# A change to a kernel

A Trainium2 kernel in Tile. Each change is traced through the code before it is run; then its result is given, and at the end why.

## The inputs

From the reference program:

~~~python
D_MODEL = 2048
BATCH = 1
SEQ = 256
DEPTH = 2
DEC_BATCH = 8
DEC_SEQ = 1
PAST_LEN = 2048
PAGE_SIZE = 128
N_EVEN = (DEPTH + 1) // 2
N_ODD = DEPTH // 2
MIX_HALF = D_MODEL // 2
RET_HEADS = 4
RET_DK = MIX_HALF // RET_HEADS
RET_CHUNK = 128
HG_HEADS = 8
HG_DK = MIX_HALF // HG_HEADS
HG_DV = MIX_HALF // HG_HEADS
HG_CHUNK = 64
S5_GROUP = 16
S5_GROUPS = D_MODEL // S5_GROUP
S5_STATE = 64
D_FF = -(-8 * D_MODEL // (3 * 256)) * 256
ROPE_BASE = 10000.0
EPS = 1e-6
kernel_name = "retention_hgrn2_s5_hybrid_step"
~~~

The reference program's inputs, by name, type and shape:

~~~text
x_prompt: float32 [1, 256, 2048]
x_sample: float32 [8, 1, 2048]
state_ret: float32 [1, 8, 4, 256, 256]
state_hgrn: float32 [1, 8, 8, 128, 128]
state_s5_re: float32 [1, 8, 128, 64]
state_s5_im: float32 [1, 8, 128, 64]
attn_norm_g: float32 [1, 2048]
w_in: float32 [1, 2048, 8192]
ret_gn_g: float32 [1, 1024]
hg_lb: float32 [3, 1024]
hg_gn_g: float32 [1, 1024]
w_out: float32 [1, 2048, 2048]
ssm_norm_g: float32 [1, 2048]
s5_lam_re: float32 [1, 128, 64]
s5_lam_im: float32 [1, 128, 64]
s5_log_dt: float32 [1, 128]
s5_b_re: float32 [1, 128, 64, 16]
s5_b_im: float32 [1, 128, 64, 16]
s5_c_re: float32 [1, 128, 16, 64]
s5_c_im: float32 [1, 128, 16, 64]
s5_d: float32 [1, 2048]
w_glu_a: float32 [1, 2048, 2048]
w_glu_b: float32 [1, 2048, 2048]
ffn_norm_g: float32 [2, 2048]
w_ffn_gate: float32 [2, 2048, 5632]
w_ffn_up: float32 [2, 2048, 5632]
w_ffn_down: float32 [2, 5632, 2048]
final_norm_g: float32 [2048]
~~~

## The kernel

This version passes the check below. Parts that the changes do not touch are left out, as marked.

~~~python
from contextlib import ExitStack
import numpy as np
import concourse.bacc as bacc
import concourse.bass as bass
import concourse.tile as tile
from concourse import mybir
from concourse.bass_utils import run_bass_kernel_spmd
F32 = mybir.dt.float32
F32R = mybir.dt.float32r
AF = mybir.ActivationFunctionType
OP = mybir.AluOpType
D = 2048
KT = 16
NP = 256
NS = 8
T = NP + NS
DFF = 5632
FT = DFF // 128
RH = 4
HH = 8
EPS = 1e-6
CHUNKS = ((0, 16), (16, 32), (32, 44))
KPERM = [0, 1, 2, 3, 4, 5, 8, 9, 10, 11, 12, 13, 14, 15, 6, 7]
C_MASK, C_KDEC, C_W = 0, 7 * 64, 7 * 64 + 8
P_G0, P_GF0, P_G1, P_GF1, P_GFIN, P_RGN, P_HGN, P_LB, P_W = 0, 16, 32, 48, 64, 80, 88, 96, 120
class Block:
    def __init__(self, evac, tag="acc", bufs=2):
        self.evac, self.tag, self.bufs = evac, tag, bufs
        self.done = self.total = 0
        self.acc = None
class Unit:
    def __init__(self, blk, ap, rhs):
        self.blk, self.ap, self.rhs = blk, ap, rhs
        self.nk = len(rhs)
        blk.total += self.nk
class Step:
    def __init__(self, ctx, tc):
        self.tc, self.nc = tc, tc.nc
        pool = lambda name, **kw: ctx.enter_context(tc.tile_pool(name=name, bufs=1, **kw))
# ... lines 40 to 44 left out
        self.mx = None
        self.units, self.order, self.active = [], [], []
        self.nd = self.nsp = 0
        self.extra = 0
        self.relief = 0
        self.every = 0
        self.acts = None
        self.hold = None
    def plan(self, segs):
        for u, a, b in segs:
            if a == 0:
                u.idx = len(self.units)
                self.units.append(u)
            self.order.append((u, a, b))
    def plan_blocks(self, blocks):
        for us in blocks:
            self.plan([(u, 0, u.nk) for u in us])
    def load(self, i):
        u = self.units[i]
        u.raw = self.wp.tile([128, 8, 128], F32, name="raw", bufs=4)[:, :u.nk]
        self.nc.sync.dma_start(u.raw, u.ap)
    def split(self, i):
        u = self.units[i]
        u.hi = self.wp.tile([128, 8, 128], F32R, name="whi", bufs=4)[:, :u.nk]
        u.lo = self.wp.tile([128, 8, 128], F32R, name="wlo", bufs=4)[:, :u.nk]
        self.nc.scalar.activation(u.hi, u.raw, AF.Copy)
        e = self.nc.vector
        if self.relief > 0:
            self.relief -= 1
            e = self.nc.gpsimd
        elif self.every and i % self.every == 0:
            e = self.nc.gpsimd
        e.tensor_sub(u.lo, u.raw, u.hi.bitcast(F32))
    def ahead(self, i):
        low = min([i] + [e[0].idx for e in self.order[:4] if not callable(e)])
        n = min(len(self.units), low + 4)
        m = min(len(self.units), low + 8)
        while self.nsp < min(i + 4, n) or self.nd < min(i + 8, m):
            if self.nd < min(self.nsp + 4, m):
                self.load(self.nd)
                self.nd += 1
            else:
                self.split(self.nsp)
                self.nsp += 1
    def stream(self):
        mm = self.nc.tensor.matmul
        while self.order:
            u = self.order.pop(0)
            if callable(u):
                u()
                continue
            u, a, b = u
            self.ahead(u.idx)
            k = u.blk
            if k.acc is None:
                k.acc = self.ps.tile([128, 512], F32, name=k.tag, bufs=k.bufs)[:, :T]
            for j in range(a, b):
                while u.rhs[j]() is None:
                    self.extra += 1
                    self.slot()
                h, l = u.rhs[j]()
                mm(k.acc, u.hi[:, j], h, start=k.done == 0, stop=False)
                mm(k.acc, u.hi[:, j], l, start=False, stop=False)
                k.done += 1
                mm(k.acc, u.lo[:, j], h, start=False, stop=k.done == k.total)
            if k.done == k.total:
                if self.hold is None:
                    k.evac(k.acc)
                else:
                    self.hold.append((k.evac, k.acc))
            self.slot()
    def slot(self):
        for g in list(self.active):
            if next(g, "end") == "end":
                self.active.remove(g)
    def drain(self):
        while self.active:
            self.slot()
    def phase(self):
        if self.mx is not None:
            self.mxs.close()
        self.mxs = ExitStack()
        self.mx = self.mxs.enter_context(self.tc.tile_pool(name=f"mx{len(self.units)}", bufs=1))
    def pt(self, tag="t", bufs=2):
        return self.ps.tile([128, 512], F32, name="p" + tag, bufs=bufs)
    def st(self, tag, bufs=1, w=T, dt=F32):
        return self.mx.tile([128, w], dt, name=tag, bufs=bufs)
    def act_set(self, name):
        if self.acts != name:
            self.nc.scalar.preload_act_table_set(name)
        self.acts = name
    def act(self, out, in_, func, **kw):
        if func in (AF.Ln, AF.Exp):
            self.act_set("natural_log_exp_and_others")
        else:
            self.acts = None
        self.nc.scalar.activation(out, in_, func, **kw)
    def rstd(self, out, sq, scale=1.0, w=T, tag=""):
        V = self.nc.vector
        t = self.st("lnt" + tag, 1)[:, :w]
        self.act(t, sq, AF.Ln, scale=scale, bias=self.eps)
        self.act(out, t, AF.Exp, scale=-0.5)
        yield
        V.scalar_tensor_tensor(t, out, -0.5 * scale, out, op0=OP.mult, op1=OP.mult)
        V.scalar_tensor_tensor(t, sq, EPS / scale, t, op0=OP.add, op1=OP.mult)
        yield
        V.scalar_tensor_tensor(out, t, 1.5, out, op0=OP.add, op1=OP.mult)
    def setup(self):
        per, nc = self.per, self.nc
        self.par = per.tile([128, P_W], F32, name="par")
        self.ident = per.tile([128, 128], F32, name="ident")
        self.xh = per.tile([128, KT, T], F32R, name="xh")
        self.xl = per.tile([128, KT, T], F32R, name="xl")
        self.a2h = per.tile([128, KT, T], F32R, name="a2h")
        self.a2l = per.tile([128, KT, T], F32R, name="a2l")
        self.R = per.tile([128, T], F32, name="R")
        self.onesD = per.tile([128, 128], F32, name="onesD")
        nc.vector.memset(self.onesD, 1.0 / D)
        self.eps = per.tile([128, 1], F32, name="eps")
        nc.vector.memset(self.eps, EPS)
        self.xmov = [(lambda kt=kt: (self.xh[:, kt], self.xl[:, kt])) for kt in range(KT)]
    def big(self):
        return self.per.tile([128, KT, T], F32, name="x")
    def operand(self, kt, g):
        gk = self.par[:, g + kt:g + kt + 1]
        self.nc.scalar.activation(self.xh[:, kt], self.x[:, kt], AF.Copy, scale=gk)
        self.nc.vector.scalar_tensor_tensor(self.xl[:, kt], self.x[:, kt], gk, self.xh[:, kt].bitcast(F32),
                                            op0=OP.mult, op1=OP.subtract)
    def square(self, kt, ss):
        if kt == 0:
            self.nc.scalar.activation(ss, self.x[:, kt], AF.Square)
        else:
            sq = self.st("sq", 2)
            self.nc.scalar.activation(sq, self.x[:, kt], AF.Square)
            self.nc.vector.tensor_add(ss, ss, sq)
    def token_rstd(self, ss):
        p = self.pt()
        self.nc.tensor.matmul(p[:, :T], self.onesD, ss, start=True, stop=True)
        yield from self.rstd(self.R, p[:, :T])
    def norm(self, ss):
        self.hold = []
        def run():
            yield from self.token_rstd(ss)
            held, self.hold = self.hold, None
            for f, acc in held:
                f(acc)
        self.active.append(run())
def layer0(S, I, O):
    nc, per, mx = S.nc, S.per, S.mx
    V, A, G, PE = nc.vector, nc.scalar, nc.gpsimd, nc.tensor
    big, operand, square, token_rstd, xmov = S.big, S.operand, S.square, S.token_rstd, S.xmov
    xh, xl, a2h, a2l, R, par, ident = S.xh, S.xl, S.a2h, S.a2l, S.R, S.par, S.ident
    S.x = x = big()
    cst = mx.tile([128, C_W], F32, name="cst")
    ones = {D: S.onesD}
    for n in (1, 256):
        ones[n] = mx.tile([128, 128], F32, name=f"ones{n}")
        V.memset(ones[n], 1.0 / n)
    warm = mx.tile([128, 1], F32, name="warm")
    V.memset(warm, 0.0)
    ready = set()
    amov = [(lambda kt=kt: (a2h[:, kt], a2l[:, kt]) if kt in ready else None) for kt in KPERM]
    cosR = mx.tile([128, T], F32, name="cosR")
    sinR = mx.tile([128, T], F32, name="sinR")
    lb = mx.tile([128, HH], F32, name="lb")
    lb1 = mx.tile([128, HH], F32, name="lb1")
    qz = mx.tile([128, 2, NS, 32], F32, name="qz")
    G.memset(qz, 0.0)
    def finish(kt, a, sg):
        V.tensor_mul(a, a, sg)
        A.activation(a2h[:, kt], a, AF.Copy)
        yield
        V.tensor_sub(a2l[:, kt], a, a2h[:, kt].bitcast(F32))
        ready.add(kt)
    def bcast_rows(v, n, name):
        d = S.dr.tile([128 * n, NS], F32, name=name + "d", bufs=2)
        for i in range(n):
            G.dma_start(d[128 * i:128 * i + 128], v[i][:, NP:T])
        vb = mx.tile([128, 2048], F32, name="vb", bufs=1)[:, :128 * n * NS].rearrange("p (v s) -> p v s", s=NS)
        G.dma_start(vb, bass.AP(tensor=d.tensor, offset=d.offset, ap=[[0, 128], [NS, 128 * n], [1, NS]]))
        return vb
    def qz_fill(t, q):
        for h in range(2):
            V.tensor_copy(qz[:, t, 4 * h:4 * h + 4, h:h + 1],
                          q[:, NP + 4 * h:NP + 4 * h + 4].rearrange("p (s o) -> p s o", o=1))
# ... lines 230 to 243 left out
    def ret_sample(h, H):
        st = {}
        def fetch(t, c):
            st[t, c] = mx.tile([128, 4, 256], F32, name="st", bufs=4)
            G.dma_start(st[t, c], I["sret"][h, t, :, 4 * c:4 * c + 4])
# ... lines 249 to 253 left out
        for _ in range(3):
# ... lines 255 to 257 left out
        def update(t, c):
            k, stc = H[f"kr{t}"], st[t, c]
            if c == 0:
                V.tensor_scalar(k[:, NP:], k[:, NP:], 1.0 / 16, None, op0=OP.mult)
            A.activation(stc, stc, AF.Copy, scale=gammas[h])
            for g in range(4):
                s = 4 * c + g
                V.scalar_tensor_tensor(stc[:, g], vb[:, :, s], k[:, NP + s:NP + s + 1], stc[:, g],
                                       op0=OP.mult, op1=OP.add)
        def read(t, c):
            for g in range(4):
                PE.matmul(p[32 * g:32 * g + 32, :256], qz[:, t, 4 * c + g], st[t, c][:, g], start=t == 0 and c == 0,
                          stop=t == 1 and c == 1, tile_position=(0, 32 * g))
            G.dma_start(O["o_sret"][h, t, :, 4 * c:4 * c + 4], st[t, c])
# ... lines 272 to 359 left out
    def hg_sample(h, H):
        st = mx.tile([128, NS, 128], F32, name="st", bufs=4)
# ... lines 362 to 365 left out
        for _ in range(3):
# ... lines 367 to 385 left out
    score = [mx.tile([128, 2, 128], F32, name=f"score{i}") for i in range(2)]
# ... lines 387 to 390 left out
    def hg_head(h, H):
# ... lines 392 to 398 left out
        P = {0: f[:, :NP]}
        def decay(l):
            Pv = P[l - 1].rearrange("p (b t) -> p b t", t=2)
            bc = lambda t: Pv[:, :, t:t + 1].to_broadcast([128, NP >> l, 1 << (l - 1)])
            kv, qv = halves(k, l - 1), halves(q, l - 1)
            V.tensor_mul(kv[:, :, 0, :], kv[:, :, 0, :], bc(1))
            V.tensor_mul(qv[:, :, 1, :], qv[:, :, 1, :], bc(0))
            off = NP - (NP >> (l - 1))
            P[l] = pw[:, off:off + (NP >> l)]
            V.tensor_mul(P[l], Pv[:, :, 0], Pv[:, :, 1])
# ... lines 409 to 421 left out
        at = 256
# ... lines 423 to 476 left out
    def in_block(b, evac):
        blk = Block(evac)
        return [Unit(blk, I["w_in"][b, :, 8 * i:8 * i + 8, :], xmov[8 * i:8 * i + 8]) for i in range(2)]
    def rot_first(H, n):
        def f(acc):
            H[n + "c"], H[n + "s"] = H["big"][:, 0], H["big"][:, 1]
            V.tensor_mul(H[n + "c"], acc, cosR)
            V.tensor_mul(H[n + "s"], acc, sinR)
        return f
    def rot_second(H, n):
        def f(acc):
            u1, u2 = H["big"][:, 2], H["big"][:, 3]
            V.tensor_mul(u1, acc, sinR)
            V.tensor_mul(u2, acc, cosR)
            i = 4 if n == "q" else 6
            r0, r1 = H["big"][:, i], H["big"][:, i + 1]
            V.tensor_sub(r0, H[n + "c"], u1)
            V.tensor_add(r1, H[n + "s"], u2)
            H[n + "r0"], H[n + "r1"] = r0, r1
        return f
    def place(H, tag):
        if tag == 8:
            H["big"] = big()
        return H["big"][:, tag] if isinstance(tag, int) else S.st(tag, 2)
    def plain(H, n, tag):
        def f(acc):
            H[n] = place(H, tag)
            V.tensor_mul(H[n], acc, R)
        return f
    def silu(H, n, tag):
        def f(acc):
            t = S.st("pre", 1)
            V.tensor_mul(t, acc, R)
            H[n] = place(H, tag)
            S.act(H[n], t, AF.Silu)
        return f
    def forget(H, h):
        def f(acc):
            t = S.st("pre", 1)
            V.tensor_mul(t, acc, R)
            S.act(t, t, AF.Sigmoid)
            H["f"], H["k"] = S.st("hf", 2), S.st("hk", 2)
            V.tensor_scalar(H["f"], t, lb1[:, h:h + 1], lb[:, h:h + 1], op0=OP.mult, op1=OP.add)
            V.tensor_scalar(H["k"], H["f"], -1.0, 1.0, op0=OP.mult, op1=OP.add)
        return f
    heads, samples = [], []
    def ret_blocks(h):
        H = {}
        heads.append((ret_head, h, H))
        samples.append(ret_sample(h, H))
        return [in_block(16 + 2 * h, plain(H, "v0", 8)), in_block(17 + 2 * h, plain(H, "v1", 9)),
                in_block(8 + 2 * h, rot_first(H, "k")), in_block(9 + 2 * h, rot_second(H, "k")),
                in_block(2 * h, rot_first(H, "q")), in_block(2 * h + 1, rot_second(H, "q")),
                in_block(24 + 2 * h, silu(H, "g0", 10)), in_block(25 + 2 * h, silu(H, "g1", 11))]
    def hg_blocks(h):
        H = {}
        heads.append((hg_head, h, H))
        samples.append(hg_sample(h, H))
        return [in_block(48 + h, plain(H, "v", "hv")), in_block(40 + h, forget(H, h)),
                in_block(32 + h, silu(H, "q", "hq")), in_block(56 + h, silu(H, "g", "hg"))]
# ... lines 537 to 542 left out
    S.plan([(b[0], 0, 8) for b in blocks[:4]] + [(b[1], 0, 8) for b in blocks[:4]])
    S.plan_blocks(blocks[4:])
    SY = nc.sync
    u0 = S.units[0]
    u0.raw = S.wp.tile([128, 8, 128], F32, name="raw", bufs=4)
    u0.hi = S.wp.tile([128, 8, 128], F32R, name="whi", bufs=4)
    u0.lo = S.wp.tile([128, 8, 128], F32R, name="wlo", bufs=4)
# ... lines 550 to 563 left out
    S.nd = 4
    A.activation(warm, warm, AF.Copy)
    for kt in range(0, 8, 2):
# ... lines 567 to 570 left out
    vb = mx.tile([128, 2048], F32, name="vb", bufs=1)
    sp = [vb[:, 2 * T * i:2 * T * i + 2 * T] for i in range(3)]
    def squares(n):
        t = sp[n and 1 + n % 2]
        A.activation(t, x[:, 2 * n:2 * n + 2].rearrange("p a n -> p (a n)"), AF.Square)
        if n:
            G.tensor_add(sp[0], sp[0], t)
# ... lines 578 to 583 left out
    S.nsp = 4
# ... lines 585 to 588 left out
    S.hold = []
# ... lines 590 to 605 left out
        held, S.hold = S.hold, None
        for f, acc in held:
            f(acc)
    def lower_bounds():
        e = mx.tile([128, 4, HH], F32, name="lbe")
# ... lines 611 to 623 left out
    def fetch_x(nt):
        if nt < KT:
            xin[nt] = S.st("hv", 2)
            G.dma_start(xin[nt], I["xT"][:, nt])
# ... lines 628 to 632 left out
        for _ in range(4):
# ... lines 634 to 664 left out
    S.every = 8
    S.active.append(mixers())
    def out_first(nt, g, ss):
        def f(acc):
            if nt == 0:
                S.x = big()
            V.tensor_add(S.x[:, nt], xin.pop(nt), acc)
            fetch_x(nt + 2)
            if nt == KT - 1:
                operand(nt, g)
                square(nt, ss)
            else:
                S.active.append(next_operand(nt, g, ss))
        return f
    def next_operand(nt, g, ss):
        yield
        operand(nt, g)
        square(nt, ss)
    ss1 = per.tile([128, T], F32, name="ssx", bufs=2)
# ... lines 684 to 688 left out
    def sampled():
        while state["samp"]:
            S.slot()
    for i, b in enumerate(ob[:6]):
        if i == 5:
            S.order.append(sampled)
        S.plan([(b[0], 0, 8)])
        if i in (0, 1, 2, 3):
            S.order.append(S.slot)
    S.plan([(b[1], i, j) for i, j in ((0, 4), (4, 6), (6, 8)) for b in ob[:4]])
    S.plan([(b[1], 0, 8) for b in ob[4:6]])
# ... lines 700 to 703 left out
MAGIC = 12582912.0
def cmul(V, o, a, b, t):
    V.tensor_mul(t[0], a[0], b[0])
    V.tensor_mul(t[1], a[1], b[1])
    yield
    V.tensor_sub(o[0], t[0], t[1])
    V.tensor_mul(t[0], a[0], b[1])
    yield
    V.tensor_mul(t[1], a[1], b[0])
    V.tensor_add(o[1], t[0], t[1])
    yield
def s5_tables(S, I):
    nc = S.nc
    V, A, G, PE = nc.vector, nc.scalar, nc.gpsimd, nc.tensor
    outer, inner = ExitStack(), ExitStack()
    mo = outer.enter_context(S.tc.tile_pool(name="s5o", bufs=1))
    mp = [inner.enter_context(S.tc.tile_pool(name="s5i", bufs=1))]
    new = lambda name, shape, bufs=1, dt=F32: mp[0].tile(shape, dt, name=name, bufs=bufs)
    keep = lambda name, shape: mo.tile(shape, F32, name=name)
    col = lambda name: new(name, [128, 64])
    prm = new("prm", [128, 3, 64])
    G.dma_start(prm, I["s5p"])
    dg, dcol = keep("dg", [128, 2, KT]), keep("dcol", [128, KT])
    G.dma_start(dg, I["s5dk"])
    G.tensor_mul(dcol, dg[:, 0], dg[:, 1])
    mask16 = keep("mask16", [128, 16])
    G.dma_start(mask16, I["mask16"])
    lr, li, ld = prm[:, 0], prm[:, 1], prm[:, 2]
    S.every = 3
    ts, tt, stt = V.tensor_scalar, V.tensor_tensor, V.scalar_tensor_tensor
    yield
    def vexp(x, e, em1):
        xc, k, r, p, s2 = (col(f"e{i}") for i in range(5))
        ts(xc, x, -87.0, 88.0, op0=OP.max, op1=OP.min)
        ts(k, xc, 1.4426950408889634, None, op0=OP.mult)
        ts(k, k, MAGIC, None, op0=OP.add)
        ts(k, k, -MAGIC, None, op0=OP.add)
        stt(r, k, -LN2H, xc, op0=OP.mult, op1=OP.add)
        stt(r, k, -LN2L, r, op0=OP.mult, op1=OP.add)
        yield
        ts(p, r, 1.0 / 40320, None, op0=OP.mult)
        for i in (5040, 720, 120, 24, 6, 2, 1):
            stt(p, p, 1.0 / i, r, op0=OP.add, op1=OP.mult)
            if i == 120:
                yield
        yield
        ts(k, k, 127.0, 8388608.0, op0=OP.add, op1=OP.mult)
        ki = new("ki", [128, 64], 1, mybir.dt.int32)
        V.tensor_copy(ki, k)
        s2 = ki.bitcast(F32)
        V.tensor_mul(p, p, s2)
        if e is not None:
            V.tensor_add(e, p, s2)
        if em1 is not None:
            ts(k, s2, -1.0, None, op0=OP.add)
            V.tensor_add(em1, p, k)
        yield
# ... lines 761 to 784 left out
    def double(s, cm):
        stt(p, cm, 1.0, s, op0=OP.add, op1=OP.mult)
        stt(cm, s, -2.0, s, op0=OP.mult, op1=OP.mult)
        ts(s, p, 2.0, None, op0=OP.mult)
# ... lines 789 to 826 left out
    for _ in range(3):
# ... lines 828 to 837 left out
        if j % 4 == 3:
            yield
    rs, rcm, rar, rai = (keep(n, [128, 64]) for n in ("rs", "rcm", "rar", "rai"))
    for o, i in ((rs, s), (rcm, cm), (rar, ar), (rai, ai)):
        A.activation(o, i, AF.Copy)
    yield
    inner.close()
    inner = ExitStack()
    mp[0] = inner.enter_context(S.tc.tile_pool(name="s5k", bufs=1))
    def rotations():
        rot, s, cm = S.rot, rs, rcm
        cc, k, p = col("cc"), col("rk"), col("rp")
        G.memset(rot[:, 0, :, 0:1], 1.0)
        G.memset(rot[:, 1, :, 0:1], 0.0)
        n = 1
        while n < 32:
            ts(cc, cm, 1.0, None, op0=OP.add)
            V.tensor_mul(p, cc, cc)
# ... lines 856 to 867 left out
            else:
                w = min(n, 8)
                for off in range(0, n, w):
                    t = [new(f"rt{i}", [128, 64, 8])[:, :, :w] for i in range(2)]
                    bc = lambda v: one(v).to_broadcast([128, 64, w])
                    yield from cmul(V, [rot[:, i, :, n + off:n + off + w] for i in range(2)],
                                    [rot[:, i, :, off:off + w] for i in range(2)], (bc(cc), bc(s)), t)
# ... lines 875 to 884 left out
    for i in range(2):
        G.memset(bz[i], 0.0)
        G.memset(kp[i], 0.0)
    S.wb, S.wc, S.bn = [], [], []
    exp4 = lambda v, n: v.rearrange("p q (o c) -> p q o c", o=1).to_broadcast([128, 4, n, 16])
    pow4 = lambda v, n: v.rearrange("p q (e o) -> p q e o", o=1).to_broadcast([128, 4, n, 16])
    def coefs(kt):
        bc = new("bc", [128, 5, 4, 16], 2)
        G.dma_start(bc, I["s5t"][kt])
        return bc
    def through(kt, Tt, W):
        yield
        Bz, Kp = bz[kt % 2], kp[kt % 2]
        p = S.pt()
        for q in range(4):
            for i in range(2):
                PE.matmul(p[32 * q:32 * q + 32, :128], Bz[:, i, q].rearrange("p r c -> p (r c)"),
                          Tt[:, i, q, :8].rearrange("p e c -> p (e c)"), start=i == 0, stop=i == 1,
                          tile_position=(0, 32 * q))
        A.activation(Kp[:, 112:], p[:, :128], AF.Copy)
        stt(Kp[:, 112:128], mask16, dcol[:, kt:kt + 1], Kp[:, 112:128], op0=OP.mult, op1=OP.add)
        A.activation(k0[:, kt], Kp[:, 112:128], AF.Copy)
        yield
        yield
        d = S.dr.tile([128, 8, 256], F32, name=f"wb{kt}", bufs=1)
        S.wb.append(d)
        w = new("wbt", [128, 1024])
        wv = w.rearrange("p (q r i s) -> p i q r s", q=4, r=2, i=2)
        for i in range(2):
            p = S.pt()
            for q in range(4):
                PE.transpose(p[:, 128 * q:128 * q + 128], W[:, i, q].rearrange("p j c -> p (j c)"), S.ident)
            A.activation(wv[:, i], p.rearrange("p (q r s) -> p q r s", q=4, r=2), AF.Copy)
            yield
        for j in range(8):
            G.dma_start(d[16 * j:16 * j + 16, :, 128:].rearrange("c g x -> g c x"),
                        Kp[:, 16 * (7 - j):16 * (7 - j) + 128])
        G.dma_start(d[:, :, :128], w.rearrange("p (g x) -> p g x", g=8))
        if kt % 4 == 0:
            S.bn.append(S.dr.tile([128, 4, 128], F32, name=f"bn{kt // 4}", bufs=1))
        for q in range(4):
            G.dma_start(S.bn[-1][32 * q:32 * q + 32, kt % 4].rearrange("(c r) x -> c r x", r=2),
                        w[112:, 256 * q:256 * q + 256].rearrange("c (r x) -> c r x", r=2))
    S.every = 4
    pend = []
    def tick(turn=False):
        for g in list(pend):
            if next(g, "end") == "end":
                pend.remove(g)
        if turn:
            next(turns, None)
    for kt in range(KT):
# ... lines 937 to 947 left out
        for _ in cmul(G, [bb[:, i] for i in range(2)], [bc[:, i] for i in range(2)], c2, tm):
# ... lines 949 to 951 left out
        C, P = [exp4(bc[:, 2 + i], 9) for i in range(2)], [pow4(pw[:, i, q4], 9) for i in range(2)]
        Tt = new("T", [128, 2, 4, 9, 16], 2)
        scratch = lambda n: [new(f"t{i}", [128, 4, 9, 16])[:, :, :n] for i in range(2)]
        t = scratch(9)
        V.tensor_mul(t[0], C[0], P[0])
# ... lines 957 to 960 left out
        yield
        V.tensor_add(Tt[:, 0], t[0], t[1])
        tick()
        yield
# ... lines 965 to 970 left out
        yield
        V.tensor_sub(Tt[:, 1], t[0], t[1])
        tick()
        yield
        Bz = bz[kt % 2]
        for h in range(2):
            A.activation(Bz[64 * h:64 * h + 64, :, :, h], bb[64 * h:64 * h + 64], AF.Copy)
        d = S.dr.tile([128, 2, 4, 128], F32, name=f"wc{kt}", bufs=1)
        G.dma_start(d, Tt[:, :, :, 1:9].rearrange("p r q e c -> p r q (e c)"))
        S.wc.append(d)
        tick(True)
        yield
        W = new("W", [128, 2, 4, 8, 16])
        B, P = [exp4(bb[:, i], 8) for i in range(2)], [pow4(fall[:, i, q4], 8) for i in range(2)]
        t = scratch(8)
# ... lines 986 to 992 left out
        V.tensor_mul(t[0], B[0], P[1])
        V.tensor_mul(t[1], B[1], P[0])
        yield
        V.tensor_add(W[:, 1], t[0], t[1])
        tick(True)
        yield
        pend.append(through(kt, Tt, W))
    while pend:
        tick(True)
        yield
    S.k0 = S.dr.tile([128, KT, 16], F32, name="k0d", bufs=1)
    G.dma_start(S.k0, k0)
    for _ in turns:
        yield
    inner.close()
    inner = ExitStack()
    mp[0] = inner.enter_context(S.tc.tile_pool(name="s5h", bufs=1))
    cts = {}
    def fetch_ct(kt):
        if kt < KT:
            cts[kt] = new("ct", [128, 4, 128], 2)
            G.dma_start(cts[kt], I["s5c"][:, kt:kt + 4])
    fetch_ct(0)
    pa = S.pt()
    PE.transpose(pa[:64, :128], rar, S.ident)
    PE.transpose(pa[:64, 128:256], rai, S.ident)
    at = new("at", [64, 256])
    A.activation(at, pa[:64, :256], AF.Copy)
    ad = S.dr.tile([2, 4, 2, KT, 64], F32, name="ad", bufs=1)
    for r in range(2):
        for h in range(2):
            G.dma_start(ad[r, :, h].rearrange("q k x -> k q x"), at[:, 128 * r + 64 * h:128 * r + 64 * h + 64])
    yield
    S.ah = S.dr.tile([64, KT, 2, 64], F32, name="ah", bufs=1)
    py = S.pt("o", 1)
    mask2 = new("mask2", [128, 2])
    G.dma_start(mask2, I["mask2"])
    for h in range(2):
        a8 = new("a8", [64, 2, 8, 64])
        for r in range(2):
            G.dma_start(a8[:, r], bass.AP(tensor=ad.tensor, offset=ad.offset + 8192 * r + 512 * h,
                                          ap=[[1024, 8], [0, 8], [1, 512]]))
        h0 = new("h0", [64, 2, 8, 64])
        G.dma_start(h0, I["s5h"][:, :, 8 * h:8 * h + 8])
        for _ in range(3):
            yield
        t = [new(f"rt{i}", [64, 8, 64]) for i in range(2)]
        ah = new("ah", [64, 8, 2, 64])
        yield from cmul(V, [ah[:, :, r] for r in range(2)], [a8[:, r] for r in range(2)],
                        [h0[:, r] for r in range(2)], t)
        G.dma_start(S.ah[:, 8 * h:8 * h + 8], ah)
        yield
        for b in range(2):
            kt = 8 * h + 4 * b
            ct = cts.pop(kt)
            fetch_ct(kt + 4)
            A.activation(ct[64:], ct[64:], AF.Copy, scale=-1.0)
            yield
            pa = S.pt()
            for k in range(4):
                PE.transpose(pa[:, 64 * k:64 * k + 64], ah[:, 4 * b + k].rearrange("p r s -> p (r s)"), S.ident[:64, :64])
            hT = new("hT", [128, 256])
            A.activation(hT, pa[:, :256], AF.Copy)
            yield
            for k in range(4):
                o = 16 * (kt + k)
                for q in range(4):
                    PE.matmul(py[32 * q:32 * q + 32, o:o + 16], ct[:, k, 32 * q:32 * q + 32],
                              hT[:, 64 * k + 16 * q:64 * k + 16 * q + 16], start=True, stop=True,
                              tile_position=(0, 32 * q))
    yield
    ym = new("ym", [128, KT, 2, NS])
    V.tensor_mul(ym, py[:, :256].rearrange("p (k r s) -> p k r s", k=KT, r=2),
                 mask2.rearrange("p (a r o) -> p a r o", a=1, o=1).to_broadcast([128, KT, 2, NS]))
    V.tensor_add(S.y0, ym[:, :, 0], ym[:, :, 1])
    inner.close()
    outer.close()
    S.tables = True
def s5(S, I, O, ss, zready):
    nc, per, wp = S.nc, S.per, S.wp
    V, A, G, PE, SY = nc.vector, nc.scalar, nc.gpsimd, nc.tensor, nc.sync
    while not S.tables:
        yield
    pool = ExitStack()
    mp = pool.enter_context(S.tc.tile_pool(name="s5m", bufs=1))
    new = lambda name, shape, bufs=1: mp.tile(shape, F32, name=name, bufs=bufs)
    flat = lambda v: v.rearrange("p a b -> p (a b)")
    wcs = [new(f"wcs{i}", [128, 1024]) for i in range(8)]
    WB = {}
    ring = lambda name, dt: wp.tile([128, 8, 128], dt, name=name, bufs=4)
    def load_wb(kt, hs=(0, 1)):
        for h in hs:
# ... lines 1085 to 1092 left out
            elif kt in (8, 9, 15):
                t = flat(ring("whi", F32R).bitcast(F32))
            else:
                o = {(1, 1): 12, (10, 0): 12, (10, 1): 0, (11, 0): 0, (11, 1): 4, (12, 0): 4, (12, 1): 8, (13, 0): 8, (13, 1): 12}[kt, h]
                t = flat((S.a2h, S.a2l)[h][:, o:o + 4].bitcast(F32))[:, :1024]
            WB[kt, h] = t.rearrange("p (g x) -> p g x", g=4)
            SY.dma_start(WB[kt, h], S.wb[kt][:, 4 * h:4 * h + 4])
    def load_wc(kt):
        if kt < KT:
            SY.dma_start(wcs[kt % 8], S.wc[kt].rearrange("p i q x -> p (i q x)"))
    for _ in range(4):
        yield
    for kt in range(2, 6):
        for h in range(2):
            load_wb(kt, (h,))
            yield
            yield
# ... lines 1110 to 1120 left out
    for kt in range(KT):
# ... lines 1122 to 1125 left out
    fin = new("fin", [128, 2, 64])
    while S.X is None:
        yield
    for kt in range(2):
        for h in range(2):
            load_wb(kt, (h,))
            yield
            yield
    load_wb(10, (0,))
    yield
    while S.nd < len(S.units):
        yield
    for kt in range(6, 8):
        load_wb(kt)
    while S.nsp < len(S.units):
        yield
    for kt in range(8, 10):
        load_wb(kt)
    yield "last"
    load_wb(10, (1,))
    load_wb(11)
    load_wb(12)
    p = S.pt()
# ... lines 1149 to 1159 left out
    for _ in S.rstd(rj, ms, w=40):
        pass
    S.act_set("gelu_apprx_tanh_and_others")
    U, X = S.U, S.X
    Hb = [X[:, 1056 * i:1056 * i + 1056].rearrange("p (r a n) -> p r a n", r=2, a=16) for i in range(2)]
    tm = X[:, 3136:4160].rearrange("p (r x) -> p r x", r=2)
    def scale(e, a, b):
        u = U[:, a:b].rearrange("p k r (q n) -> p (k r q) n", q=4)
        e.tensor_mul(u, u, rj[:, :32].rearrange("p (o n) -> p o n", o=1).to_broadcast([128, 8 * (b - a), 32]))
# ... lines 1169 to 1176 left out
    def products(kb, ks=range(4)):
        for k in ks:
            p = S.pt()
            v = p.rearrange("p (b r x) -> p b r x", b=4, r=2)
            for r in range(2):
                for q in range(4):
                    PE.matmul(v[32 * q:32 * q + 32, :, r], U[:, 4 * kb + k, r, 32 * q:32 * q + 32],
                              WB[4 * kb + k, q // 2][:, 2 * (q % 2) + r].rearrange("p (b x) -> p b x", b=4),
                              start=r == 0, stop=True, tile_position=(0, 32 * q), skip_group_check=True)
            if k % 2 == 0:
                sB[kb, k // 2] = flat(ring("wlo", F32R).bitcast(F32))
            A.activation(sB[kb, k // 2][:, 512 * (k % 2):512 * (k % 2) + 512], p, AF.Copy)
    def to_states(kb, ks=range(4)):
        if 0 in ks:
            pT[kb] = [S.pt("a", 2) for _ in range(2)]
        for k in ks:
            for i in range(2):
                o = 512 * (k % 2) + 128 * i
                PE.transpose(pT[kb][i][:, 128 * k:128 * k + 128], sB[kb, k // 2][:, o:o + 128], S.ident)
    def inject(kb):
        pc[kb] = [S.pt("o", 1), S.pt("s", 1)]
        for r in range(2):
            for i in range(2):
                o = pc[kb][r][:, 256 * i:256 * i + 256].rearrange("p (k b x) -> p k b x", k=2, b=2)
                v = sB[kb, i].rearrange("p (k b r x) -> p k b r x", k=2, b=4, r=2)[:, :, 2:, r]
                if kb == 0:
                    PE.matmul(o, S.ident, v, start=i == 0, stop=True, skip_group_check=True)
                else:
                    A.activation(o, v, AF.Copy)
    mags = {}
    def multipliers(kb):
        mags[kb] = new("magx", [128, 16, 32])
        A.activation(mags[kb], S.mag8[:, 16 * kb:16 * kb + 16].rearrange("p (a o) -> p a o", o=1).to_broadcast([128, 16, 32]),
                     AF.Copy)
        G.memset(mags[kb][:, :, 0:1], 0.0)
    H = {}
    def turn(kb, a=0, b=512):
        if a == 0:
            H[kb, "w"] = [S.ps.tile([128, 512], F32, name="acc", bufs=2) if kb < 3 else S.pt() for _ in range(2)]
        c, s = (flat(S.rot[:, i, 16 * kb:16 * kb + 16])[:, a:b] for i in range(2))
        p = [v[:, a:b] for v in pT[kb]]
        w0, w1, t0, t1 = [v[:, a:b] for v in H[kb, "w"]] + [tm[:, i, a:b] for i in range(2)]
        V.tensor_mul(w0, p[0], c)
        V.tensor_mul(t0, p[1], s)
        V.tensor_mul(w1, p[1], c)
        V.tensor_mul(t1, p[0], s)
        V.tensor_add(w0, w0, t0)
        V.tensor_sub(w1, w1, t1)
# ... lines 1225 to 1240 left out
    def outputs(kb):
        for k in range(4):
            W = wcs[(4 * kb + k) % 8].rearrange("p (i q x) -> p i q x", i=2, q=4)
# ... lines 1244 to 1255 left out
    def activate(kb):
        for i in range(2):
            zs[kb, i] = new("zs", [128, 512], 2)
            for r in range(2):
                A.activation(zs[kb, i].rearrange("p (y r) -> p r y", r=2)[:, r], pc[kb][r][:, 256 * i:256 * i + 256],
                             AF.Gelu_apprx_tanh)
    def features(kb):
        for i in range(2):
            zt = new("zt", [128, 512], 2)
            V.transpose(zt, zs[kb, i])
            for k in range(2):
                kt = 4 * kb + 2 * i + k
                v = lambda t: t[:, kt, :NP].rearrange("p (n j) -> p j n", j=8)
                src = zt[:, 256 * k:256 * k + 256].rearrange("p (j n) -> p j n", j=8)
                A.activation(v(S.a2h), src, AF.Copy)
                (G if kb < 3 else V).tensor_sub(v(S.a2l), src, v(S.a2h).bitcast(F32))
    def sample():
        p = S.pt()
        for kt in range(KT):
# ... lines 1275 to 1306 left out
    for kt in range(4):
# ... lines 1308 to 1343 left out
    for _ in range(2):
# ... lines 1345 to 1358 left out
    yield
    pool.close()
def sample_states(S, I, O):
    nc = S.nc
    flat = lambda v: v.rearrange("p a b -> p (a b)")
    pool = ExitStack()
    mp = pool.enter_context(S.tc.tile_pool(name="s5s", bufs=1))
    mask8 = mp.tile([128, 8], F32, name="mask8")
    nc.sync.dma_start(mask8, I["mask8"])
    for kb in range(4):
        ah, bn = mp.tile([64, 4, 128], F32, name="ah"), mp.tile([128, 4, 128], F32, name="bn")
        nc.sync.dma_start(ah, S.ah[:, 4 * kb:4 * kb + 4].rearrange("p k r s -> p k (r s)"))
        nc.sync.dma_start(bn, S.bn[kb])
        um = mp.tile([128, 4, 8, NS], F32, name="um")
        nc.gpsimd.tensor_mul(um, mask8.rearrange("p (a g o) -> p a g o", a=1, o=1).to_broadcast([128, 4, 8, NS]),
                             S.us[:, 4 * kb:4 * kb + 4].rearrange("p k (o s) -> p k o s", o=1).to_broadcast(
                                 [128, 4, 8, NS]))
        for _ in range(4):
            yield
        p = S.pt()
        for k in range(4):
            nc.tensor.matmul(p[:64, 128 * k:128 * k + 128], flat(um[:, k]), bn[:, k], start=True, stop=True)
        nc.vector.tensor_add(flat(ah), flat(ah), p[:64])
        nc.sync.dma_start(O["o_s5s"][:, 4 * kb:4 * kb + 4], ah)
        yield
    pool.close()
def out_block(ap, mov, ev, n=2):
    blk = Block(ev)
    w = len(mov) // n
    return [Unit(blk, ap[:, w * i:w * i + w], mov[w * i:w * i + w]) for i in range(n)]
def ffn(S, I, layer, after):
    V, A = S.nc.vector, S.nc.scalar
    R = S.R
    hmov = [(lambda k=k: (S.a2h[:, k], S.a2l[:, k])) for k in range(KT)]
    def gate(H):
        def f(acc):
            t, H["s"] = S.st("pre", 2), S.st("sg", 2)
            V.tensor_mul(t, acc, R)
            S.act(H["s"], t, AF.Silu)
        return f
    def up(H, k):
        def f(acc):
            t = S.st("up", 2)
            V.tensor_mul(t, acc, R)
            V.tensor_mul(t, t, H["s"])
            A.activation(S.a2h[:, k], t, AF.Copy)
            V.tensor_sub(S.a2l[:, k], t, S.a2h[:, k].bitcast(F32))
        return f
    def down(nt, last):
        def f(acc):
            V.tensor_add(S.x[:, nt], S.x[:, nt], acc)
            if last:
                after(nt)
        return f
    blocks = []
    for a, b in CHUNKS:
        for k in range(a, b):
            H = {}
            blocks += [out_block(I["w_gu"][layer, k, 0], S.xmov, gate(H)),
                       out_block(I["w_gu"][layer, k, 1], S.xmov, up(H, k - a))]
        for nt in range(KT):
            blocks.append(out_block(I["w_dn"][layer, nt, :, a:b], hmov[:b - a], down(nt, b == FT)))
    S.plan_blocks(blocks)
def glu(S, I, zready, after):
    V, A = S.nc.vector, S.nc.scalar
    zmov = [(lambda k=k: (S.a2h[:, k], S.a2l[:, k]) if k in zready else None) for k in range(KT)]
    def lin(H):
        def f(acc):
            H["a"] = S.st("pre", 2)
            A.activation(H["a"], acc, AF.Copy)
        return f
    def sig(H, nt):
        def f(acc):
            t = S.st("sg", 2)
            S.act(t, acc, AF.Sigmoid)
            V.tensor_mul(t, t, H["a"])
            V.tensor_add(S.x[:, nt], S.x[:, nt], t)
            after(nt)
        return f
    pairs = []
    for nt in range(KT):
        H = {}
        pairs.append([out_block(I["w_glu"][nt, 0], zmov, lin(H)), out_block(I["w_glu"][nt, 1], zmov, sig(H, nt))])
    first = pairs[0] + pairs[1]
    for b in pairs[1]:
        b[0].blk.tag = "pa"
    S.plan([(b[0], 0, 8) for b in first] + [(b[1], 0, 4) for b in first] + [(b[1], 4, 8) for b in first])
    for p in pairs[2:]:
        S.plan_blocks(p)
def build(ctx, tc, I, O):
    S = Step(ctx, tc)
# ... lines 1450 to 1452 left out
    ssx = lambda: S.per.tile([128, T], F32, name="ssx", bufs=2)
    def into_norm(g, ss):
        def after(nt):
            S.operand(nt, g)
            S.square(nt, ss)
        return after
    zready = set()
    S.tables, S.X = False, None
    ss = layer0(S, I, O)
    ss1 = []
    def into_ffn0():
        S.drain()
        S.phase()
        S.mag8 = S.mx.tile([128, 64], F32, name="mag8")
        S.rot = S.mx.tile([128, 2, 64, 32], F32, name="rot")
        S.y0 = S.mx.tile([128, KT, NS], F32, name="y0")
        S.us = S.mx.tile([128, KT, NS], F32, name="us")
        ss1.append(ssx())
        S.norm(ss)
        S.active.append(early())
    gen = s5(S, I, O, ss1, zready)
    def early():
        yield from s5_tables(S, I)
        for v in gen:
            if v == "last":
                return
            yield
    def rows(nt):
        if nt == 0:
            S.act_set("natural_log_exp_and_others")
            S.U = S.per.tile([128, KT, T], F32, name="xh").rearrange("p a b -> p (a b)")[:, :4096].rearrange(
                "p (k r n) -> p k r n", k=KT, r=2)
            S.X = S.per.tile([128, KT, T], F32, name="xl").rearrange("p a b -> p (a b)")
        t = S.X[:, 2112 + 256 * (nt % 4):2112 + 256 * (nt % 4) + 256]
        nc.vector.transpose(t.rearrange("p (j c) -> p j c", j=8), S.x[:, nt, :NP].rearrange("p (n j) -> p j n", j=8))
        yield
        yield
        p = S.pt()
        for r in range(2):
            nc.tensor.transpose(p[:, 128 * r:128 * r + 128], t[:, r::2], S.ident)
        nc.scalar.activation(S.U[:, nt].rearrange("p r n -> p (r n)"), p[:, :256], AF.Copy)
    def after_ffn0(nt):
        if nt < KT - 1:
            S.square(nt, ss1[0])
        else:
            S.last = S.st("sq", 2)
            nc.scalar.activation(S.last, S.x[:, nt], AF.Square)
        g = rows(nt)
        next(g)
        S.active.append(g)
    S.order.append(into_ffn0)
    ffn(S, I, 0, after_ffn0)
    S.stream()
    S.drain()
    S.wide = S.units[-1].lo
    ss2 = ssx()
    def after_glu(nt):
        if nt == 0:
            S.xh = S.per.tile([128, KT, T], F32R, name="xh")
            S.xl = S.per.tile([128, KT, T], F32R, name="xl")
        S.operand(nt, P_GF1)
        S.square(nt, ss2)
    ss3, y = [], []
    def into_ffn1():
        ss3.append(ssx())
        S.norm(ss2)
        S.active.append(sample_states(S, I, O))
    def after_all(nt):
        if nt == KT - 3:
            S.act_set("natural_log_exp_and_others")
        if nt == 0:
            y.append(S.per.tile([128, KT, T], F32, name="xh"))
        if nt < KT - 1:
            S.square(nt, ss3[0])
        else:
            S.last = S.st("sq", 2)
            nc.scalar.activation(S.last, S.x[:, nt], AF.Square)
        nc.scalar.activation(y[0][:, nt], S.x[:, nt], AF.Copy, scale=S.par[:, P_GFIN + nt:P_GFIN + nt + 1])
    glu(S, I, zready, after_glu)
    for v in gen:
        if v == "glu":
            break
    S.active.append(gen)
    S.order.append(into_ffn1)
    ffn(S, I, 1, after_all)
    S.stream()
# ... lines 1539 to 1541 left out
    for _ in S.rstd(S.R, p[:, :T]):
        pass
    y = y[0]
    for a, b, e in ((0, 1, nc.vector), (1, 2, nc.vector), (2, 4, nc.vector), (4, 6, nc.gpsimd), (6, 8, nc.vector),
                    (8, 10, nc.vector), (10, 12, nc.gpsimd), (12, 14, nc.vector), (14, 16, nc.vector)):
        e.tensor_mul(y[:, a:b], y[:, a:b], S.R.rearrange("p (o n) -> p o n", o=1).to_broadcast([128, b - a, T]))
        nc.sync.dma_start(O["o_y"][:, a:b], y[:, a:b])
    S.mxs.close()
def host(inputs):
    f = lambda n: np.asarray(inputs[n])
    A = {}
    perm = np.arange(D).reshape(64, 2, 16).transpose(0, 2, 1).reshape(-1)
# ... lines 1554 to 1556 left out
    def wblk(w, k, n):
        return np.ascontiguousarray(w.reshape(k, 128, n, 128).transpose(2, 1, 0, 3))
# ... lines 1559 to 1599 left out
    h0 = np.stack([f("state_s5_re")[0], f("state_s5_im")[0]]).reshape(2, NS, KT, 8, 64)
# ... lines 1601 to 1606 left out
OUT = {"o_sret": (RH, 2, 128, NS, 256), "o_shg": (HH, 128, NS, 128), "o_pret": (RH, 2, 128, 256), "o_phg": (HH, 128, 128),
       "o_s5p": (128, 2, 64), "o_s5s": (64, KT, 128), "o_y": (128, KT, T)}
def kernel(**inputs):
    arrays = host(inputs)
    nc = bacc.Bacc("TRN2", target_bir_lowering=False, num_devices=1)
    I = {n: nc.dram_tensor(n, a.shape, mybir.dt.from_np(a.dtype), kind="ExternalInput").ap() for n, a in arrays.items()}
    O = {n: nc.dram_tensor(n, s, F32, kind="ExternalOutput").ap() for n, s in OUT.items()}
# ... lines 1614 to 1627 left out
~~~

## The check

Each version is built for the chip and then run in the instruction-level simulator with its race detector on. The run must end, and the outputs must be finite and agree with the reference within bounds. A version can fail by a data race, a semaphore race, a deadlock, NaN or inf, wrong values, a read of memory that it has not written, or a refusal by the build. The simulator fills memory that was never written with NaN and refuses most reads of bytes that still belong to an earlier tile. Tile gives a tile its slot at its first write; tiles of one tag take their slots in the order in which the code first writes them, while other ready work may be reordered; a deadlock over slots is found when the kernel is built. The race detector takes semaphore waits and drains, with what follows from them, as order. Queue order serves between TensorE's matmuls and transposes, except in the row-tile case below; on another engine it does not order a compute instruction's write after an earlier compute instruction's read, whatever the distance. It also counts as data races, when nothing orders them, two engines on one PSUM bank and 32-partition quadrant, reads included; two matmuls from different row tiles of one tiling mode into one bank and quadrant; and two Pool instructions in which different Q7 cores both read or both write the same 16 partitions, the cores being counted from each operand's start partition. A wait on an engine's compute instruction covers its earlier compute instructions. Most reads of SBUF or PSUM bytes last written under another tensor's name are refused, padding included.

## Change 1, to the kernel above

~~~diff
--- before.py
+++ after.py
@@ -50,6 +50,7 @@
         self.every = 0
         self.acts = None
         self.hold = None
+        self.later = []
     def plan(self, segs):
         for u, a, b in segs:
             if a == 0:
@@ -114,11 +115,14 @@
                     self.hold.append((k.evac, k.acc))
             self.slot()
     def slot(self):
+        later, self.later = self.later, []
+        for f in later:
+            f()
         for g in list(self.active):
             if next(g, "end") == "end":
                 self.active.remove(g)
     def drain(self):
-        while self.active:
+        while self.active or self.later:
             self.slot()
     def phase(self):
         if self.mx is not None:
@@ -729,7 +733,8 @@
     mask16 = keep("mask16", [128, 16])
     G.dma_start(mask16, I["mask16"])
     lr, li, ld = prm[:, 0], prm[:, 1], prm[:, 2]
-    S.every = 3
+    S.every = 0
+    print('loop start', S.nsp-4)
     ts, tt, stt = V.tensor_scalar, V.tensor_tensor, V.scalar_tensor_tensor
     yield
     def vexp(x, e, em1):
@@ -841,6 +846,7 @@
     for o, i in ((rs, s), (rcm, cm), (rar, ar), (rai, ai)):
         A.activation(o, i, AF.Copy)
     yield
+    print('inner close at unit',S.nsp-4)
     inner.close()
     inner = ExitStack()
     mp[0] = inner.enter_context(S.tc.tile_pool(name="s5k", bufs=1))
@@ -916,16 +922,16 @@
                 PE.transpose(p[:, 128 * q:128 * q + 128], W[:, i, q].rearrange("p j c -> p (j c)"), S.ident)
             A.activation(wv[:, i], p.rearrange("p (q r s) -> p q r s", q=4, r=2), AF.Copy)
             yield
+        yield
         for j in range(8):
-            G.dma_start(d[16 * j:16 * j + 16, :, 128:].rearrange("c g x -> g c x"),
+            nc.sync.dma_start(d[16 * j:16 * j + 16, :, 128:].rearrange("c g x -> g c x"),
                         Kp[:, 16 * (7 - j):16 * (7 - j) + 128])
-        G.dma_start(d[:, :, :128], w.rearrange("p (g x) -> p g x", g=8))
+        nc.sync.dma_start(d[:, :, :128], w.rearrange("p (g x) -> p g x", g=8))
         if kt % 4 == 0:
             S.bn.append(S.dr.tile([128, 4, 128], F32, name=f"bn{kt // 4}", bufs=1))
         for q in range(4):
-            G.dma_start(S.bn[-1][32 * q:32 * q + 32, kt % 4].rearrange("(c r) x -> c r x", r=2),
+            nc.sync.dma_start(S.bn[-1][32 * q:32 * q + 32, kt % 4].rearrange("(c r) x -> c r x", r=2),
                         w[112:, 256 * q:256 * q + 256].rearrange("c (r x) -> c r x", r=2))
-    S.every = 4
     pend = []
     def tick(turn=False):
         for g in list(pend):
@@ -976,7 +982,7 @@
         for h in range(2):
             A.activation(Bz[64 * h:64 * h + 64, :, :, h], bb[64 * h:64 * h + 64], AF.Copy)
         d = S.dr.tile([128, 2, 4, 128], F32, name=f"wc{kt}", bufs=1)
-        G.dma_start(d, Tt[:, :, :, 1:9].rearrange("p r q e c -> p r q (e c)"))
+        nc.sync.dma_start(d, Tt[:, :, :, 1:9].rearrange("p r q e c -> p r q (e c)"))
         S.wc.append(d)
         tick(True)
         yield
@@ -996,6 +1002,7 @@
         V.tensor_add(W[:, 1], t[0], t[1])
         tick(True)
         yield
+        print('kt',kt,'unit',S.nsp-4)
         pend.append(through(kt, Tt, W))
     while pend:
         tick(True)
@@ -1004,15 +1011,19 @@
     G.dma_start(S.k0, k0)
     for _ in turns:
         yield
+    for _ in range(4):
+        yield
+    print('inner close at unit',S.nsp-4)
     inner.close()
     inner = ExitStack()
     mp[0] = inner.enter_context(S.tc.tile_pool(name="s5h", bufs=1))
     cts = {}
     def fetch_ct(kt):
         if kt < KT:
-            cts[kt] = new("ct", [128, 4, 128], 2)
+            cts[kt] = new("ct", [128, 4, 128], 4)
             G.dma_start(cts[kt], I["s5c"][:, kt:kt + 4])
-    fetch_ct(0)
+    for kt in range(0, KT, 4):
+        fetch_ct(kt)
     pa = S.pt()
     PE.transpose(pa[:64, :128], rar, S.ident)
     PE.transpose(pa[:64, 128:256], rai, S.ident)
@@ -1027,15 +1038,20 @@
     py = S.pt("o", 1)
     mask2 = new("mask2", [128, 2])
     G.dma_start(mask2, I["mask2"])
+    a8s, h0s = [], []
     for h in range(2):
-        a8 = new("a8", [64, 2, 8, 64])
+        a8 = new("a8", [64, 2, 8, 64], 2)
         for r in range(2):
             G.dma_start(a8[:, r], bass.AP(tensor=ad.tensor, offset=ad.offset + 8192 * r + 512 * h,
                                           ap=[[1024, 8], [0, 8], [1, 512]]))
-        h0 = new("h0", [64, 2, 8, 64])
+        h0 = new("h0", [64, 2, 8, 64], 2)
         G.dma_start(h0, I["s5h"][:, :, 8 * h:8 * h + 8])
-        for _ in range(3):
-            yield
+        a8s.append(a8)
+        h0s.append(h0)
+    for _ in range(6):
+        yield
+    for h in range(2):
+        a8, h0 = a8s[h], h0s[h]
         t = [new(f"rt{i}", [64, 8, 64]) for i in range(2)]
         ah = new("ah", [64, 8, 2, 64])
         yield from cmul(V, [ah[:, :, r] for r in range(2)], [a8[:, r] for r in range(2)],
@@ -1045,7 +1061,6 @@
         for b in range(2):
             kt = 8 * h + 4 * b
             ct = cts.pop(kt)
-            fetch_ct(kt + 4)
             A.activation(ct[64:], ct[64:], AF.Copy, scale=-1.0)
             yield
             pa = S.pt()
@@ -1065,6 +1080,7 @@
     V.tensor_mul(ym, py[:, :256].rearrange("p (k r s) -> p k r s", k=KT, r=2),
                  mask2.rearrange("p (a r o) -> p a r o", a=1, o=1).to_broadcast([128, KT, 2, NS]))
     V.tensor_add(S.y0, ym[:, :, 0], ym[:, :, 1])
+    print('inner close at unit',S.nsp-4)
     inner.close()
     outer.close()
     S.tables = True
@@ -1096,6 +1112,7 @@
                 o = {(1, 1): 12, (10, 0): 12, (10, 1): 0, (11, 0): 0, (11, 1): 4, (12, 0): 4, (12, 1): 8, (13, 0): 8, (13, 1): 12}[kt, h]
                 t = flat((S.a2h, S.a2l)[h][:, o:o + 4].bitcast(F32))[:, :1024]
             WB[kt, h] = t.rearrange("p (g x) -> p g x", g=4)
+            print('load_wb',kt,h,S.nsp-4,S.nd)
             SY.dma_start(WB[kt, h], S.wb[kt][:, 4 * h:4 * h + 4])
     def load_wc(kt):
         if kt < KT:
@@ -1394,16 +1411,18 @@
         def f(acc):
             t, H["s"] = S.st("pre", 2), S.st("sg", 2)
             V.tensor_mul(t, acc, R)
-            S.act(H["s"], t, AF.Silu)
+            S.later.append(lambda: S.act(H["s"], t, AF.Silu))
         return f
     def up(H, k):
         def f(acc):
             t = S.st("up", 2)
             V.tensor_mul(t, acc, R)
             V.tensor_mul(t, t, H["s"])
-            A.activation(S.a2h[:, k], t, AF.Copy)
-            V.tensor_sub(S.a2l[:, k], t, S.a2h[:, k].bitcast(F32))
+            S.later.append(lambda: parts(k, t))
         return f
+    def parts(k, t):
+        A.activation(S.a2h[:, k], t, AF.Copy)
+        V.tensor_sub(S.a2l[:, k], t, S.a2h[:, k].bitcast(F32))
     def down(nt, last):
         def f(acc):
             V.tensor_add(S.x[:, nt], S.x[:, nt], acc)
@@ -1487,6 +1506,8 @@
         nc.vector.transpose(t.rearrange("p (j c) -> p j c", j=8), S.x[:, nt, :NP].rearrange("p (n j) -> p j n", j=8))
         yield
         yield
+        if nt < KT - 1:
+            yield
         p = S.pt()
         for r in range(2):
             nc.tensor.transpose(p[:, 128 * r:128 * r + 128], t[:, r::2], S.ident)
@@ -1500,10 +1521,13 @@
         g = rows(nt)
         next(g)
         S.active.append(g)
+    print('units before ffn0',len(S.units))
     S.order.append(into_ffn0)
     ffn(S, I, 0, after_ffn0)
+    print('units with ffn0',len(S.units))
     S.stream()
     S.drain()
+    print('after',S.nsp)
     S.wide = S.units[-1].lo
     ss2 = ssx()
     def after_glu(nt):
~~~

### Trace

1. The diff, hunk by hunk.
 - `__init__`: adds the list `self.later`.
 - `slot`/`drain`: `slot` first runs and empties `later`, then steps `active`; `drain` also loops while `later` is non-empty.
 - `s5_tables` start: `S.every` goes from 3 to 0, plus prints.
 - `through`: one extra yield; the `d` (wb) and `bn` stores move from the Pool queue to `nc.sync`. `S.every = 4` is removed.
 - The wc store from `Tt` moves to `nc.sync`.
 - Four more yields stand before the s5k pool closes.
 - Pool s5h: `ct` bufs 2 to 4, all four fetched at once; `a8` and `h0` bufs 1 to 2, loaded before the loop.
 - Prints in `load_wb` and elsewhere.
 - `ffn`: the Silu of `gate` and the hi/lo parts of `up` are appended to `S.later`; tags `pre`, `sg`, `up`, operands `a2h`/`a2l`.
 - `rows`: one extra yield for `nt < KT - 1`.

2. The prints use `S.nsp`, `S.nd`, `kt`, `h` and `len(S.units)`, all bound where they are read. `parts` is defined in `ffn` before any deferred lambda runs. Each lambda captures the `H`, `t` and `k` of its own call, so no late binding mixes blocks.

3. The moved stores. Does `nc.sync` lose an order that Pool's queue gave? `d[..., 128:]` reads `Kp`, written by ScalarE and VectorE; `d[:, :, :128]` reads `w`, written by ScalarE. Both are tile accesses, and Tile tracks dependencies by access history and generates the semaphores, whichever queue issues. Plain fp32 copies are legal from SP. The later `load_wb` reads `S.wb[kt]` on SP, and its dependency is on the DRAM tile. `S.bn[-1]`: is it still the right tile after the extra yield? `bn` is appended at `kt % 4 == 0` in the same uninterrupted stretch as its use, after the yield, and the generators in `pend` advance in creation order, one step per tick each, so the order over kt holds.

4. The extra yield before the stores lengthens `through`. `Kp = kp[kt % 2]` was written by its own `through`; the next writer of that buffer is `through(kt + 2)`, started two trips later. Tile places the WAR wait for any reuse that the program order shows, but values depend on program order. `tick` is called in each of several places per kt: at least two `tick()` and three `tick(True)` on printed lines, so five steps per trip. `through` has yields: one at the start, two after `k0`, two in the loop, one added, six in all, so it ends on its seventh step, at the latest in the next-but-one trip. `through(kt + 2)` is appended only after that trip's five ticks, ten steps later, so `Kp` is stored before it is overwritten. `w` (bufs 1) is allocated by `through(kt + 1)` at its fourth step, ninth in the older one's count; the older one has ended. Nothing breaks here.

5. Pool s5h. Growth per partition: `ct` two more of 2048 bytes, `a8` 4096, `h0` 4096, 12288 bytes in all. The whole SBUF total cannot be formed because `per`, `wp` and other lines are left out. Each `ct` tile is fetched once and popped once (kt 0, 4, 8, 12), and `a8s[h]`, `h0s[h]` are both DMA-written before the second loop. All reads have writers.

6. `rows`: `t` uses X columns 2112 + 256·(nt % 4), so four rows are live in turn. With one more yield the transposes come one slot later. A final-chunk `down` block has 12 rhs entries in two units of 6, so two slots per nt; three yields, the first consumed by `next(g)`, finish within about two nt, below the four-deep reuse.

7. `later` on the ordinary path. After a gate block's last unit, `stream` calls `k.evac(k.acc)` and then `self.slot()`, which runs the deferred Silu at once. The matching up evacuation comes two units later. For chunk 0, middle k = 7, `H["s"]` is therefore written before `V.tensor_mul(t, t, H["s"])`. `parts` likewise runs before the next unit's matmuls, so `a2h[:, k]` is written before the `down` blocks read it. The ordinary path holds.

8. `later` on the held path. `into_ffn0` runs `S.norm(ss)`, which sets `self.hold = []` and appends `run()`. Does the deferred Silu of the first gate still precede the first up? The plan puts gate units g0, g1 and up units u0, u1 next, each with 8 rhs entries of `S.xmov` and never None, so each gives exactly one slot.
 - g0, slot 1: `run` issues the onesD matmul, Ln and Exp, and stops at the first yield of `rstd`.
 - g1: `k.done == k.total`, hold is a list, so the gate is appended. Slot 2: two `scalar_tensor_tensor`, second yield.
 - u0, slot 3: `later` is taken first, and it is empty. Then `run` issues the last `scalar_tensor_tensor`, sets `self.hold` to None, and calls the gate's `f(acc)`: `t` and `H["s"]` are allocated, `t` is written, and the Silu is appended to `later`, after this slot's `later` pass.
 - u1: the matmuls finish, hold is None, so `k.evac` runs immediately, before the slot. `up` issues `V.tensor_mul(t, t, H["s"])`. The Silu is still in `later`; it is issued only in slot 4.

9. Can some other line write `H["s"]` or run a slot between slot 3 and that evacuation? `ahead` only loads and splits; the rhs loop calls `slot` only on None. `early()`, stepped in slot 3 after `run`, drives `s5_tables`, whose first stretch runs no slot. So none does. The tile is a fresh `sg` tile of the `mx` pool opened by `phase()`, and this is its first access: a read with no writer before it. Tile keeps the program order of a read and a later write of one tile, so the later Silu becomes a write after that read and cannot repair it.

10. `into_ffn1` calls `S.norm(ss2)` in the same way, and the same count of slots gives the same read in layer 1. There `sg` slots held sigmoid values of the glu before, so the bytes are another tile's data.

11. Weighing. The other hunks closed or leave only an unformed space total. The read in step 8 is fixed by the order of issue, on every schedule, and is met at the first up block of the first feed-forward. A tile gets its slot at its first write, so the builder might object to a slotless read in another form, but the fault itself is a read of memory never written. The forecast is a failure of that kind.

Verdict before the run: it reads memory that it has not written, or goes out of bounds (chance of passing: 4 in 100).

### Result

The version read memory that it had not written, or went out of bounds.

~~~text
RuntimeError: Attempt to read data for sbuf tensor sg_7196 (id: 833) accessed memory that's potentially conflicting with
  - st_5607 (line 251, 
~~~

## Trying a fix

Step 8 found this fault. `sg_7196` is the first gate's unwritten `H["s"]`, read by `up`. The bytes still belong to `st_5607`, from line 251, the `st` tile of `fetch` in `ret_sample`. The message is cut there. `run` in `norm` must issue the Silu itself, covering both layers.

~~~diff
--- before.py
+++ after.py
@@ -193,4 +193,7 @@
             for f, acc in held:
                 f(acc)
+            later, self.later = self.later, []
+            for f in later:
+                f()
         self.active.append(run())
 def layer0(S, I, O):
~~~

The held gate evacuation now queues its Silu and `run` issues it in the same slot, before the last up unit ends, so `H["s"]` has its writer in both layers. The ordinary deferral is untouched, and no tile or byte is added. The build had already placed all the pools. What remains is a second fault that the early stop hid, in the moved stores, the longer `rows` or the s5 stage, whose left-out lines cannot be counted. Chance of passing: 80 in 100.

The patched version passed the check.

The pass bears out step 8's cause: once `run` issues the held gate's Silu itself, `H["s"]` is written before `up` reads it. It cures the fault. What it gives up is the delay of that one Silu per feed-forward; the ordinary deferral stays. By the code's order, emptying `later` in `stream` before the evacuation would serve too. Layer 1's site and the moved stores were not tested alone, and the patched version was not run on a chip.

## Why change 1 failed

The rule, from the check, is that most reads of bytes last written under another tensor's name are refused; and Tile keeps the program order of a read and a later write of one tile. Before the change `gate` issued `S.act(H["s"], t, AF.Silu)` inside its own evacuation, so holding the gate held the writer with it, and both came before any evacuation of `up`. On a chip (not run) the code's order would multiply `up` by stale data: harm.

The trace in hindsight. Step 8 decided it, and its slot count stands. Step 3 is incomplete in "written by ScalarE and VectorE": `G.memset(kp[i], 0.0)` also writes `Kp`, and the stores read its columns below 112; Tile tracks that access too, so the step's conclusion holds. Step 4 is false in "three `tick(True)` on printed lines, so five steps per trip": the loop over kt prints two `tick()` and two `tick(True)`; the third is in `while pend`. That gives at least four steps per trip, eight before `through(kt + 2)` instead of "ten steps later", still past the seventh; `w` is met at the eighth step, not the "ninth", also past it. Further ticks may lie in left-out lines. Step 9 is false in "first stretch": slot 3 is the third step of `early()`, though no printed line there runs a slot. Step 11's "memory never written" was, by the message, bytes of an earlier `st` tile. Step 10's "sigmoid values" is false: `V.tensor_mul(t, t, H["a"])` in `sig` had already multiplied them in place. The failing run stopped before it could confirm step 10's second site; the patched version covers that site too, because both layers go through `norm`.

To carry over. When an evacuation's write is deferred to a queue, trace the held path as well: an item queued after the queue was emptied in the same slot must still be issued before its reader.
